# A change to a kernel

A Trainium2 kernel in raw Bass. Each change is traced through the code before it is run; then its result is given, and at the end why.

## The inputs

From the reference program:

~~~python
D_MODEL = 1024
BATCH = 1
SEQ = 2048
DEPTH = 1
N_MIXERS = 2
ATTN_HEADS = 16
ATTN_KV_HEADS = 2
ATTN_HEAD_DIM = 64
WINDOW = 128
BLOCK = 128
ATTN_QKV_WIDTH = (ATTN_HEADS + 2 * ATTN_KV_HEADS) * ATTN_HEAD_DIM
MLSTM_HEADS = 8
MLSTM_QK_DIM = 64
MLSTM_V_DIM = 128
CHUNK = 64
MLSTM_IN_WIDTH = MLSTM_HEADS * (2 * MLSTM_QK_DIM + 2 * MLSTM_V_DIM) + 2 * MLSTM_HEADS
D_FF = 2816
CONV_WIDTH = 3
PLE_DIM = 256
LN_EPS = 1e-5
ALPHA = (2.0 * DEPTH) ** 0.25
BETA = (8.0 * DEPTH) ** -0.25
kernel_name = "hybrid_swa_sink_mlstm_convffn_deepnorm"
N_ATTN_LAYERS = _n_layers_of(0)
N_MLSTM_LAYERS = _n_layers_of(1)
_drawn_inputs = setup_inputs
def setup_inputs(seed: int = 0) -> dict:
    key = jax.random.key(seed)
    ks = jax.random.split(key, 24)
    nrm = lambda k, shape: jax.random.normal(k, shape, jnp.float32)
    NA, NM = N_ATTN_LAYERS, N_MLSTM_LAYERS
    f_bias = jnp.broadcast_to(jnp.linspace(3.0, 6.0, MLSTM_HEADS, dtype=jnp.float32), (NM, MLSTM_HEADS))
    mlstm_b_gates = jnp.concatenate(
        [0.1 * nrm(ks[8], (NM, MLSTM_HEADS)), f_bias + 0.1 * nrm(ks[9], (NM, MLSTM_HEADS))], axis=-1)
    return {
        "x": nrm(ks[0], (BATCH, SEQ, D_MODEL)),
        "p": nrm(ks[1], (DEPTH, BATCH, SEQ, PLE_DIM)),
        "attn_w_qkv": nrm(ks[2], (NA, D_MODEL, ATTN_QKV_WIDTH)) * D_MODEL ** -0.5,
        "attn_b_qkv": 0.02 * nrm(ks[3], (NA, ATTN_QKV_WIDTH)),
        "attn_sinks": 0.5 * nrm(ks[4], (NA, ATTN_HEADS)),
        "attn_w_o": nrm(ks[5], (NA, ATTN_HEADS * ATTN_HEAD_DIM, D_MODEL)) * (ATTN_HEADS * ATTN_HEAD_DIM) ** -0.5 * BETA,
        "mlstm_w_in": nrm(ks[6], (NM, D_MODEL, MLSTM_IN_WIDTH)) * D_MODEL ** -0.5,
        "mlstm_b_gates": mlstm_b_gates,
        "mlstm_w_out": nrm(ks[7], (NM, MLSTM_HEADS * MLSTM_V_DIM, D_MODEL)) * (MLSTM_HEADS * MLSTM_V_DIM) ** -0.5 * BETA,
        "ln1_g": 1.0 + 0.02 * nrm(ks[10], (DEPTH, D_MODEL)),
        "ln1_b": 0.02 * nrm(ks[11], (DEPTH, D_MODEL)),
        "ffn_w_up": nrm(ks[12], (DEPTH, D_MODEL, 2 * D_FF)) * D_MODEL ** -0.5,
        "ffn_conv_w": nrm(ks[13], (DEPTH, CONV_WIDTH, 2 * D_FF)) * CONV_WIDTH ** -0.5,
        "ffn_conv_b": 0.02 * nrm(ks[14], (DEPTH, 2 * D_FF)),
        "ffn_w_down": nrm(ks[15], (DEPTH, D_FF, D_MODEL)) * D_FF ** -0.5 * BETA,
        "ple_w": nrm(ks[16], (DEPTH, PLE_DIM, D_MODEL)) * PLE_DIM ** -0.5,
        "ple_gate_w": nrm(ks[17], (DEPTH, D_MODEL, D_MODEL)) * D_MODEL ** -0.5,
        "ple_gate_b": 0.02 * nrm(ks[18], (DEPTH, D_MODEL)),
        "ln2_g": 1.0 + 0.02 * nrm(ks[19], (DEPTH, D_MODEL)),
        "ln2_b": 0.02 * nrm(ks[20], (DEPTH, D_MODEL)),
    }
def setup_inputs(seed=0):
    import zlib
    import numpy as np
    out = dict(_drawn_inputs(seed))
    spreads = {}
    factors = {'attn_b_qkv': 5.879,
     'attn_sinks': 5.822,
     'ln1_g': 2.987,
     'ln1_b': 2.894,
     'ffn_conv_b': 6.984,
     'ple_gate_b': 64.0,
     'ln2_g': 8.07,
     'ln2_b': 8.379}
    for name, (base, spread) in spreads.items():
        noise = np.random.default_rng([zlib.crc32(name.encode()), seed]).standard_normal(out[name].shape)
        drawn = base * np.exp(spread * noise) if base else spread * noise
        out[name] = __import__('jax').numpy.asarray(drawn.astype(out[name].dtype))
    for name, factor in factors.items():
        out[name] = (out[name] * factor).astype(out[name].dtype)
    return out
~~~

## The kernel

This version passes the check below. Parts that the changes do not touch are left out, as marked.

~~~python
from contextlib import ExitStack
import concourse.bass as bass
from concourse import mybir
F32 = mybir.dt.float32
F32R = mybir.dt.float32r
ALU = mybir.AluOpType
ACT = mybir.ActivationFunctionType
P = 128
SEQ, D = 2048, 1024
HEADS, KV, HD = 16, 2, 64
FF, PLE = 2816, 256
T = 1024
NCH = SEQ // T
TT = T // P
KT = D // P
HALF = 512
PAIRS = HEADS // KV
NF = FF // P
GROUPS = NF // 2
ALPHA = 2.0 ** 0.25
EPS = 1e-5
MASKED = -1e30
U_K, U_V, U_Q, U_O, U_P, U_G, U_F = 0, 1, 2, 10, 18, 20, 28
UNITS = U_F + 3 * NF
RAW_COUNT = (1 + 10 + (UNITS - 12) // 2, 1 + (UNITS - 12) // 2)
def build(nc, x, p, w_qkv, b_qkv, sinks, w_o, ln1_g, ln1_b, w_up, conv_w, conv_b, w_down,
# ... lines 27 to 36 left out
    with ExitStack() as ctx:
        base = 16512
        ctx.enter_context(nc.sbuf_tensor("arena", [P, (nc.sbuf_usable_end - base) // 4 - 16], F32))
        taken = [base]
        def at(name, shape, dt, offset):
            return nc.alloc_sbuf_tensor_at(name, shape, dt, offset=offset)
        def room(nbytes):
            o = taken[0]
            taken[0] += (nbytes + 31) // 32 * 32
            assert taken[0] <= nc.sbuf_usable_end
            return o
        def small(name, shape, dt=F32):
            n = 4
            for s in shape[1:]:
                n *= s
            return at(name, shape, dt, room(n))
# ... lines 53 to 75 left out
        y = at("y", [P, TT, D], F32, y0)
        logit = at("logit", [P, TT, 2, 2 * P], F32, y0)
        probT = at("probT", [P, 2, 2, 2, P], F32, y0 + 16384)
        qT = [at(f"qT{i}", [P, T], F32R, y0 + 20480 + 4096 * i) for i in range(2)]
        negdist = at("negdist", [P, 2 * P], F32, y0 + 28672)
        mask = at("mask", [P, 2, 2 * P], F32, y0 + 29696)
        rows = at("rows", [P, 3, P], F32, y0)
        raw0 = room(8192)
        raw = [at(f"raw{i}", [P, 1024], F32, raw0 + 4096 * i) for i in range(2)]
        q_tmp = at("q_tmp", [P, T], F32, raw0 + 4096)
        w01 = room(16384)
        kv0 = room(4 * 4 * (T + P))
        stride = 4 * (T + P)
        kT = [at(f"kT{i}", [P, T + P], F32R, kv0 + stride * i) for i in range(2)]
        v = at("v", [P, TT + 1, P], F32, kv0 + stride * 2)
        bias = at("bias", [P, 2, 2, 2 * P], F32, kv0 + stride * 3 + 4 * P)
        wplace = [(w01, w01 + 4096), (w01 + 8192, w01 + 12288),
                  (kv0 + 4 * P, kv0 + stride + 4 * P), (kv0 + 2 * stride + 4 * P, kv0 + 3 * stride + 4 * P)]
        wst = [[at(f"w{s}{'hl'[i]}", [P, 1024], F32R, wplace[s][i]) for i in range(2)] for s in range(4)]
        ident = small("ident", [P, P])
        cw = small("cw", [P, NF, 2, 4])
        cwt = small("cwt", [P, 2, 4])
        h_tail = small("h_tail", [P, NF, 2, 2])
        cols = small("cols", [P, 26])
        bq8 = small("bq8", [P, PAIRS])
        slopes = small("slopes", [P, PAIRS, 2])
        sink_b = small("sink_b", [P, 2, PAIRS])
        pslope = small("pslope", [P, 2])
        psink = small("psink", [P, 2])
        pnsink = small("pnsink", [P, 2])
        first = small("first", [P, 1])
        negm = small("negm", [P, TT, 2])
        den = small("den", [P, TT, 2])
        smx = small("smx", [P, TT, 2])
        esink = small("esink", [P, TT, 2])
        rden = small("rden", [P, TT, 2])
        stats = small("stats", [P, 2, 2, 6])
        mv = small("mv", [P, TT, 2])
        rstd = small("rstd", [P, TT, 1])
        mhalf = small("mhalf", [P, 1])
        nmr = small("nmr", [P, TT, 1])
        ps = [ctx.enter_context(nc.psum_tensor(f"ps{i}", [P, HALF], F32)) for i in range(8)]
        def sem(name):
            return ctx.enter_context(nc.semaphore(name))
        raw_in = [sem("raw_in0"), sem("raw_in1")]
        w_hi, w_lo, rows_done = sem("w_hi"), sem("w_lo"), sem("rows_done")
        waited = sem("waited")
        const_in, const_ok, turned, cols_ok = sem("const_in"), sem("const_ok"), sem("turned"), sem("cols_ok")
        x_in_ok = [sem("x_in_ok0"), sem("x_in_ok1")]
        x_turned, x_hi, x_lo = sem("x_turned"), sem("x_hi"), sem("x_lo")
        k_ps, k_sum, k_hi, k_lo = sem("k_ps"), sem("k_sum"), sem("k_hi"), sem("k_lo")
        v_ps, v_sum, v_turned, v_ok, masks_ok = sem("v_ps"), sem("v_sum"), sem("v_turned"), sem("v_ok"), sem("masks_ok")
        q_ps, q_sum, q_hi, q_lo = sem("q_ps"), sem("q_sum"), sem("q_hi"), sem("q_lo")
        qk_done, logits_ok, sink_arg, exp_done = sem("qk_done"), sem("logits_ok"), sem("sink_arg"), sem("exp_done")
        rden_ok, prob_ok, prob_turned = sem("rden_ok"), sem("prob_ok"), sem("prob_turned")
# ... lines 131 to 147 left out
        CREDIT = {"w_lo": 1, "up_ps": 3, "q_sum": 2, "q_lo": 2, "qk_done": 5, "logits_ok": 1,
                  "pv_done": 2, "o_lo": 2, "act_lo": 1, "h_ok": 4, "conv_done": 1, "down_ps": 1,
                  "down_acc": 4, "stored": 1}
        CR = CREDIT
        def raw_of(u):
            return 0 if u == 0 or 2 <= u <= 11 else (1 if u == 1 else (u + 1) % 2)
        def raw_turn(u):
            if u < 2:
                return 0
            if u <= 11:
                return u - 1
            return 11 + (u - 13) // 2 if raw_of(u) == 0 else 1 + (u - 12) // 2
        def slot_of(u):
            if u < U_O:
                return u % 2
            if u < U_P:
                return (u - U_O) % 4
            if u < U_F:
                return (u - U_P) % 4
            return (0, 1, 0, 1)[u - U_F] if u < U_F + 4 else (0, 1, 2, 3, 0, 1)[(u - U_F - 4) % 6] if u < UNITS - 2 \
                else 2 + u % 2
        def split(slot):
            return wst[slot]
        def as_k(w):
            return w[:, :].rearrange("p (k m) -> p k m", k=KT)
        def as_2(w):
            return w[:, :].rearrange("p (k n) -> p k n", k=2)
        def wait_apart(eng, s, value):
            eng.wait_ge(s, value)
            eng.sem_inc(waited, 1)
        def f32(ap):
            return ap.bitcast(F32)
        block = ctx.enter_context(nc.Block())
        @block.sync
        def _(sp):
            def stationary(u, wv, col, w_lo_least):
                r = raw_of(u)
                wait_apart(sp, w_lo, w_lo_least)
                d = as_k(raw[r])
                sp.dma_start(d[:, 0:4, :], wv[:, 0:4, bass.ds(col, P)]).then_inc(raw_in[r], 16)
                sp.dma_start(d[:, 4:8, :], wv[:, 4:8, bass.ds(col, P)]).then_inc(raw_in[r], 16)
            def queries(j, w_lo_least):
                wait_apart(sp, w_lo, w_lo_least)
                d = as_k(raw[0])
                for h in range(2):
                    sp.dma_start(d[:, :, h * HD:(h + 1) * HD],
                                 wqkv_v[:, :, bass.ds((j + h * PAIRS) * HD, HD)]).then_inc(raw_in[0], 16)
            def moving_rows(u, wv, k, h, w_lo_least):
                r = raw_of(u)
                wait_apart(sp, w_lo, w_lo_least)
                for i in range(2):
                    sp.dma_start(raw[r][:, i * HALF:(i + 1) * HALF],
                                 wv[:, k + i, h * HALF:(h + 1) * HALF]).then_inc(raw_in[r], 16)
            def out_rows(i, w_lo_least):
                r = raw_of(U_O + i)
                h, k = i // 4, 2 * (i % 4)
                wait_apart(sp, w_lo, w_lo_least)
                for a in range(2):
                    sp.dma_start(as_2(raw[r])[a * HD:(a + 1) * HD, :, :],
                                 wo_v[0, a, :, k:k + 2, h * HALF:(h + 1) * HALF]).then_inc(raw_in[r], 16)
            def down_rows(u, f, w_lo_least):
                r = raw_of(u)
                wait_apart(sp, w_lo, w_lo_least)
                for i in range(2):
                    sp.dma_start(raw[r][:, i * HALF:(i + 1) * HALF],
                                 wdn_v[:, f, i * HALF:(i + 1) * HALF]).then_inc(raw_in[r], 16)
            with sp.Fori(0, NCH) as c:
# ... lines 215 to 224 left out
                out_rows(1, n0 + U_O + 1)
                wait_apart(sp, q_lo, 2 * PAIRS * (c + 1) + CR["q_lo"])
                out_rows(2, n0 + U_V + 1)
                out_rows(3, n0 + U_O + 2)
                wait_apart(sp, q_ps, 2 * PAIRS * (c + 1))
                sp.dma_start(p_in[:, :, :], p_v[c, :, :, :]).then_inc(p_in_ok, 16)
                wait_apart(sp, pv_done, 8 * PAIRS * (c + 1) + CR["pv_done"])
                sp.dma_start(y[:, :, :], x_v[c, :, :, :]).then_inc(y_in, 16)
                out_rows(4, n0 + U_O + 3)
# ... lines 234 to 263 left out
        def _(pe):
# ... lines 265 to 268 left out
            def mm3(o, a, b, start, stop):
                pe.matmul(o, a[0], b[0], start=start, stop=False, skip_group_check=True)
                pe.matmul(o, a[0], b[1], start=False, stop=False, skip_group_check=True)
                return pe.matmul(o, a[1], b[0], start=False, stop=stop, skip_group_check=True)
# ... lines 273 to 276 left out
            def x_turn(c, n):
                h, k = n // 8, n % 8
                if k == 0:
                    pe.wait_ge(x_in_ok[h], (c + 1) * 16)
                if n >= 6:
                    pe.wait_ge(x_lo, c * 16 + n - 5)
                for i in range(4):
                    last = pe.transpose(ps[(4, 5, 6, 7, 0, 1)[n % 6]][:, i * P:(i + 1) * P],
                                        x_in[:, 4 * h + i, k * P:(k + 1) * P], ident[:, :])
                last.then_inc(x_turned, 1)
# ... lines 287 to 299 left out
            def project_v(c):
                w = split(slot_of(U_V))
                pe.wait_ge(w_lo, c * UNITS + U_V + 1 + CR["w_lo"])
                for h in range(2):
                    for k in range(KT):
                        last = mm3(ps[4 + h][:, :], [as_k(w[i])[:, k, :] for i in range(2)],
                                   [xT[i][:, k, h * HALF:(h + 1) * HALF] for i in range(2)], k == 0, k == KT - 1)
                    last.then_inc(v_ps, 1)
            def v_turn(c):
                for h in range(2):
                    pe.wait_ge(v_sum, c * 2 + h + 1)
                    for i in range(4):
                        last = pe.transpose(ps[6 + h][:, i * P:(i + 1) * P],
                                            v_tmp[:, (4 * h + i) * P:(4 * h + i + 1) * P], ident[:, :])
                    last.then_inc(v_turned, 1)
            def pair(c, j, par, q, qk, pv, other=None):
                J = c * PAIRS + j
                w = split((par + 1) % 2)
                for b in range(TT):
                    half, slot = b // 4, b % 2
                    if pv:
                        pe.wait_ge(prob_ok, (J - 1) * 8 + b + 1)
                        if b >= 2:
                            pe.wait_ge(probT_ok[slot], (J - 1) * 4 + b // 2)
                        for kt in range(2):
                            for h in range(2):
                                last = pe.transpose(ps[4 + slot][:, (2 * kt + h) * P:(2 * kt + h + 1) * P],
                                                    logit[:, b, h, kt * P:(kt + 1) * P], ident[:, :])
                        last.then_inc(prob_turned, 1)
                    if qk:
                        if b % 4 == 0:
                            pe.wait_ge(q_lo, J * 2 + half + 1 + CR["q_lo"])
                        pe.wait_ge(logits_ok, J * 8 + b + CR["logits_ok"])
                        for n, (a, e) in enumerate(((0, 0), (0, 1), (1, 0))):
                            for h in range(2):
                                last = pe.matmul(ps[h][:, 0:2 * P],
                                                 qT[a][h * HD:(h + 1) * HD, b * P:(b + 1) * P],
                                                 kT[e][h * HD:(h + 1) * HD, b * P:(b + 2) * P],
                                                 start=n == 0, stop=n == 2, skip_group_check=True)
                        last.then_inc(qk_done, 1)
                    if q:
                        if b == 0:
                            pe.wait_ge(w_lo, c * UNITS + U_Q + j + 2 + CR["w_lo"])
                        if b % 4 == 0:
                            pe.wait_ge(q_sum, (J + 1) * 2 + half - 1 + CR["q_sum"])
                        for k in (2 * (b % 4), 2 * (b % 4) + 1):
                            last = mm3(ps[2 + half][:, :], [as_k(w[i])[:, k, :] for i in range(2)],
                                       [xT[i][:, k, half * HALF:(half + 1) * HALF] for i in range(2)],
                                       k == 0, k == KT - 1)
                        if b % 4 == 3:
                            last.then_inc(q_ps, 1)
                    if other:
                        other(b)
                    if pv:
                        pe.wait_ge(probT_ok[slot], (J - 1) * 4 + b // 2 + 1)
                        if b % 4 == 0:
                            pe.wait_ge(o_lo, (J - 1) * 2 + half - 1 + CR["o_lo"])
                        for h in range(2):
                            for kt in range(2):
                                last = pe.matmul(ps[6 + half][h * HD:(h + 1) * HD, (b % 4) * P:(b % 4 + 1) * P],
                                                 v[:, b + kt, h * HD:(h + 1) * HD], probT[:, slot, kt, h, :],
                                                 start=kt == 0, stop=kt == 1, skip_group_check=True)
                        last.then_inc(pv_done, 1)
            def rows_part(c, u, lhs, kk, k, tiles, first, last_k, done, before=None):
                w = split(slot_of(u))
                for t in tiles:
                    if before:
                        before(t)
                    last = mm3(ps[t][:, :], [lhs[i][:, k, t * P:(t + 1) * P] for i in range(2)],
                               [as_2(w[i])[:, kk, :] for i in range(2)], first, last_k)
                    if last_k:
                        last.then_inc(done, 1)
                return last
            def rows_unit(c, u, lhs, k0, a, first, last_k, done, before=None, between=None):
                pe.wait_ge(w_lo, c * UNITS + u + 1 + CR["w_lo"])
                for kk in range(2):
                    if between:
                        between(k0 + kk)
                    last = rows_part(c, u, lhs, kk, k0 + kk, range(4 * a, 4 * a + 4), first and kk == 0,
                                     last_k and kk == 1, done, before if kk == 0 else None)
                if a == 1 and not last_k:
                    last.then_inc(rows_done, 1)
            def up(c, f, F):
                for a in range(2):
                    w = split(a)
                    pe.wait_ge(w_lo, f["w"] + a)
                    for h in range(2):
                        pe.wait_ge(h_ok, F * 4 + a * 2 + h - 3 + CR["h_ok"])
                        for k in range(KT):
                            last = mm3(ps[2 * a + h][:, :], [as_k(w[i])[:, k, :] for i in range(2)],
                                       [xT[i][:, k, h * HALF:(h + 1) * HALF] for i in range(2)],
                                       k == 0, k == KT - 1)
                        last.then_inc(up_ps, 1)
            def down(c, g, wl, last_group=False):
                pe.wait_ge(w_lo, wl)
                pe.wait_ge(act_lo, c * NF + g * 2 + 2 - last_group + CR["act_lo"])
                if last_group:
                    pe.wait_ge(act_half, c + 1)
                G = (c * GROUPS + g) * 16
                for n in range(16):
                    t, h = n // 2, n % 2
                    if last_group and n == 8:
                        pe.wait_ge(act_lo, (c + 1) * NF + CR["act_lo"])
                    pe.wait_ge(down_acc, G + n - 3 + CR["down_acc"])
                    for s in range(2):
                        w = split(2 + s)
                        last = mm3(ps[4 + n % 4][:, :], [act[i][:, s, t * P:(t + 1) * P] for i in range(2)],
                                   [w[i][:, h * HALF:(h + 1) * HALF] for i in range(2)], s == 0, s == 1)
                    last.then_inc(down_ps, 1)
            with pe.Fori(0, NCH) as c:
                pe.wait_ge(cols_ok, 3)
                pe.wait_ge(down_acc, c * GROUPS * 16 + CR["down_acc"])
                for n in range(8):
                    x_turn(c, n)
                project_k(c)
                pe.wait_ge(x_lo, (c + 1) * 16)
                project_v(c)
                pe.wait_ge(k_sum, (c + 1) * 2)
                pair(c, -1, 1, True, False, False)
                v_turn(c)
                pe.wait_ge(k_lo, (c + 1) * 2)
                pair(c, 0, 0, True, True, False)
                pe.wait_ge(v_ok, (c + 1) * 2)
                with pe.Fori(0, 3) as i:
                    pair(c, i * 2 + 1, 1, True, True, True)
                    pair(c, i * 2 + 2, 0, True, True, True)
                pair(c, 7, 1, False, True, True)
                pe.wait_ge(q_sum, (c + 1) * 2 * PAIRS + CR["q_sum"])
                pe.wait_ge(logits_ok, (c + 1) * 8 * PAIRS + CR["logits_ok"])
                pe.wait_ge(w_lo, c * UNITS + U_O + 2 + CR["w_lo"])
                def first_units(b):
                    k = b // 2
                    rows_part(c, U_O + k // 2, oT, k % 2, k, (2 * (b % 2), 2 * (b % 2) + 1), k == 0, False, wo_ps)
                pair(c, 8, 0, False, False, True, first_units)
                for i in range(2):
                    rows_unit(c, U_O + i, oT, 2 * i, 1, i == 0, False, wo_ps,
                              lambda t: pe.wait_ge(o_lo, (c + 1) * 2 * PAIRS + CR["o_lo"] - (t < 7)) if i == 0 else None)
                pe.wait_ge(o_lo, (c + 1) * 2 * PAIRS + CR["o_lo"])
                for a in range(2):
                    for i in range(2, 4):
                        rows_unit(c, U_O + i, oT, 2 * i, a, False, i == 3, wo_ps)
                for a in range(2):
                    for i in range(4):
                        rows_unit(c, U_O + 4 + i, oT, 2 * i, a, i == 0, i == 3, wo_ps,
                                  (lambda t: pe.wait_ge(wo_acc, c * 16 + t + 1)) if i == 0 else None)
                    if a == 0:
                        pe.wait_ge(p_in_ok, (c + 1) * 16)
                        for n in range(4):
                            k, h = n // 2, n % 2
                            pe.wait_ge(wo_acc, c * 16 + 8 + n + 1)
# ... lines 450 to 456 left out
                        def before(t):
                            if h == 0 and t >= 4:
                                pe.wait_ge(wo_acc, c * 16 + 8 + t + 1)
                            if h == 1:
                                pe.wait_ge(ple_ok, c * 16 + t + 1)
                        rows_unit(c, U_P + h, pT, 0, a, True, True, ple_ps, before)
                def x1_turn(n):
                    h, k = n // 8, n % 8
                    if n < 4:
                        pe.wait_ge(ple_ok, c * 16 + 12 + n + 1)
                    else:
                        pe.wait_ge(x1_sum, c * 16 + n - 3)
                    if k == 0:
                        pe.wait_ge(z_ok, c * 8 + 4 * h + 4)
                    for i in range(4):
                        last = pe.transpose(ps[4 + n % 4][:, i * P:(i + 1) * P],
                                            y[:, 4 * h + i, k * P:(k + 1) * P], ident[:, :])
                    last.then_inc(z_turned, 1)
                for n in range(4):
                    x1_turn(n)
                def turn_between(k):
                    if k > 0:
                        for n in ([3 + k] if k <= 4 else [2 * k - 2, 2 * k - 1]):
                            x1_turn(n)
                    pe.wait_ge(x1_lo, c * 16 + k + 1)
# ... lines 482 to 504 left out
                def group(g):
                    w = c * UNITS + (g - 1) * 6 + U_F + 4 + 1 + CR["w_lo"]
                    up(c, {"w": w}, c * NF + g * 2)
                    down(c, g - 1, w + 3)
                    up(c, {"w": w + 4}, c * NF + g * 2 + 1)
# ... lines 510 to 513 left out
        def _(sc):
# ... lines 515 to 521 left out
            sc.dma_start(rows[8:16, 2, :], ln1_b.rearrange("l (n q) -> (l n) q", q=P)).then_inc(const_in, 16)
            sc.dma_start(rows[16:24, 2, 0:HD], bq[0:PAIRS, :]).then_inc(const_in, 16)
            sc.dma_start(rows[16:24, 2, HD:P], bq[PAIRS:2 * PAIRS, :]).then_inc(const_in, 16)
            sc.dma_start(rows[24:25, 2, :], b_qkv[:, D:D + P]).then_inc(const_in, 16)
            sc.dma_start(rows[25:26, 2, :], b_qkv[:, D + P:D + 2 * P]).then_inc(const_in, 16)
            sc.dma_start(sink_b[:, :, :].rearrange("p a j -> p (a j)"), sinks[0, :].partition_broadcast(P)).then_inc(const_in, 16)
            sc.sem_inc(h_ok, CR["h_ok"])
            sc.sem_inc(stored, CR["stored"])
            def high(c, u, turn, freed):
                r = raw_of(u)
                sc.wait_ge(raw_in[r], (turn + 1) * 32)
                if freed is not None:
                    sc.wait_ge(*freed)
                sc.activation(split(slot_of(u))[0][:, :], raw[r][:, :], ACT.Copy).then_inc(w_hi, 1)
            def high_of(c, u, freed):
                high(c, u, c * RAW_COUNT[raw_of(u)] + raw_turn(u), freed)
            def up_used(F, a):
                return up_ps, F * 4 + a * 2 + 2 + CR["up_ps"]
            def down_used(G):
                return down_ps, (G + 1) * 16 + CR["down_ps"]
            def rows_used(c, u):
                if U_P <= u < U_G:
                    return ple_ps, c * 16 + (u - U_P + 1) * 8
                i, s, a = (u - U_O, wo_ps, 0) if u < U_P else (u - U_G, gate_ps, 6)
                return (s, c * 16 + (i // 4 + 1) * 8) if i % 4 == 3 else (rows_done, c * 12 + a + i - i // 4 + 1)
            def copy(o, i):
                return sc.activation(o, i, ACT.Copy)
            def pair(c, j, par, q, qk, pv):
                J = c * PAIRS + j
                for b in range(TT):
                    if pv and b == 4:
                        out_high(J - 1, j - 1, 0)
                    if pv and b % 2 == 1:
                        sc.wait_ge(prob_turned, (J - 1) * 8 + b + 1)
                        sc.wait_ge(pv_done, (J - 1) * 8 + b - 1 + CR["pv_done"])
                        copy(probT[:, 1, :, :, :].rearrange("p a h q -> p (a h q)"), ps[5][:, :]).then_inc(probT_ok[1], 1)
                    if b == 0 and pv:
                        exps(J - 1, TT - 1)
                    if b > 0 and qk:
                        exps(J, b - 1)
                    if b == 1 and qk:
                        q_high(J, 1)
                    if b == 5 and q:
                        q_high(J + 1, 0)
                    if b == 2 and qk:
                        sc.wait_ge(raw_in[0], (c * RAW_COUNT[0] + j + U_Q + 2) * 32)
                        sc.wait_ge(q_ps, (J + 1) * 2)
                        copy(split(par)[0][:, :], raw[0][:, :]).then_inc(w_hi, 1)
                if pv:
                    out_high(J - 1, j - 1, 1)
            def q_high(J, half):
                m = J * 2 + half
                sc.wait_ge(q_sum, m + 1 + CR["q_sum"])
                sc.wait_ge(qk_done, (J - 1) * 8 + half * 4 + 4 + CR["qk_done"])
                copy(qT[0][:, half * HALF:(half + 1) * HALF], q_tmp[:, half * HALF:(half + 1) * HALF]).then_inc(q_hi, 1)
            def out_high(J, j, g):
                sc.wait_ge(pv_done, J * 8 + 4 * g + 4 + CR["pv_done"])
                copy(oT[0][:, j, g * HALF:(g + 1) * HALF], ps[6 + g][:, :]).then_inc(o_hi, 1)
            def exps(J, b):
                sc.wait_ge(logits_ok, J * 8 + b + 1 + CR["logits_ok"])
                for h in range(2):
                    sc.activation(logit[:, b, h, :], logit[:, b, h, :], ACT.Exp, bias=negm[:, b, h:h + 1],
                                  scale=-1.0, accum_out=den[:, b, h:h + 1])
                if b % 2 == 1:
                    sc.wait_ge(sink_arg, J * 4 + b // 2 + 1)
                    sc.activation(esink[:, b - 1:b + 1, :], smx[:, b - 1:b + 1, :], ACT.Exp).then_inc(exp_done, 1)
            with sc.Fori(0, NCH) as c:
                high_of(c, U_K, up_used(c * NF - 1, 0))
                high_of(c, U_V, up_used(c * NF - 1, 1))
                for n in range(16):
                    h, k = n // 8, n % 8
                    sc.wait_ge(x_turned, c * 16 + n + 1)
                    copy(xT[0][:, k, h * HALF:(h + 1) * HALF], ps[(4, 5, 6, 7, 0, 1)[n % 6]][:, :]).then_inc(x_hi, 1)
                for h in range(2):
                    sc.wait_ge(k_sum, c * 2 + h + 1)
                    copy(kT[0][:, P + h * HALF:P + (h + 1) * HALF], k_tmp[:, h * HALF:(h + 1) * HALF]).then_inc(k_hi, 1)
                high_of(c, U_Q, (k_ps, (c + 1) * 2))
                high_of(c, U_Q + 1, (v_ps, (c + 1) * 2))
# ... lines 600 to 606 left out
                for i in range(2):
                    copy(kT[i][:, 0:P], f32(kT[i][:, T:T + P]))
                copy(v[:, 0, :], v[:, TT, :]).then_inc(kv_kept, 1)
                sc.wait_ge(kv_kept, c + 1)
                high_of(c, U_O + 2, None)
# ... lines 612 to 614 left out
                for n in range(4):
                    k, h = n // 2, n % 2
                    sc.wait_ge(p_turned, c * 4 + n + 1)
                    copy(pT[0][:, k, h * HALF:(h + 1) * HALF], ps[n][:, :]).then_inc(p_hi, 1)
                for u in (U_P, U_P + 1, U_G, U_G + 1):
                    high_of(c, u, rows_used(c, u - 4))
                for h in range(2):
                    for t in range(TT):
                        sc.wait_ge(ple_ps, c * 16 + h * 8 + t + 1)
                        copy(ple[:, t, h * HALF:(h + 1) * HALF], ps[t][:, :]).then_inc(ple_ok, 1)
                    high_of(c, U_G + 2 + h, rows_used(c, U_P + h))
                for n in range(16):
                    h, k = n // 8, n % 8
                    sc.wait_ge(x1_sum, c * 16 + n + 1)
                    copy(xT[0][:, k, h * HALF:(h + 1) * HALF], half_tmp[:, n % 2, :]).then_inc(x1_hi, 1)
                def sigmoids(h, a):
                    for t in range(4 * a, 4 * a + 4):
                        sc.wait_ge(gate_sum, c * 16 + h * 8 + t + 1)
                        sc.activation(gate[:, t, :], gate[:, t, :], ACT.Sigmoid).then_inc(gate_sig, 1)
# ... lines 634 to 642 left out
                def copy_h(F, a):
                    for h in range(2):
                        sc.wait_ge(up_ps, F * 4 + a * 2 + h + 1 + CR["up_ps"])
                        if a == 0 and h == 0:
                            sc.wait_ge(conv_done, F + CR["conv_done"])
                        copy(hb[:, a, 2 + h * HALF:2 + (h + 1) * HALF], ps[2 * a + h][:, :]).then_inc(h_ok, 1)
                def do_gelu(F):
                    sc.wait_ge(conv_g, F + 1)
                    sc.activation(gelu[:, :], conv[:, 0, :], ACT.Gelu_apprx_tanh).then_inc(gelu_ok, 1)
                def do_act(F, s, G):
                    sc.wait_ge(prod_ok, F + 1)
                    sc.wait_ge(down_ps, G * 16 + CR["down_ps"])
                    copy(act[0][:, s, :], prod[:, :]).then_inc(act_hi, 1)
                def ffn_high(g, i):
                    u = U_F + 4 + i
                    if i in (2, 3):
                        freed = down_used(c * GROUPS + g - 2)
                    else:
                        freed = up_used(c * NF + 2 * g - (1 if i < 2 else 0), i % 2)
                    high(c, u, c * RAW_COUNT[raw_of(u)] + raw_turn(u) + (g - 1) * 3, freed)
                F = c * NF
# ... lines 664 to 676 left out
                def group(g, last):
                    F = c * NF + g * 2
# ... lines 679 to 696 left out
                    else:
                        do_gelu(F + 1)
                        copy_h(F + 1, 1)
                        for s, ok, done in ((slice(0, HALF), prod_half, act_hi_half), (slice(HALF, T), prod_ok, act_hi)):
                            sc.wait_ge(ok, c + 1 if ok is prod_half else F + 2)
                            copy(act[0][:, 1, s], prod[:, s]).then_inc(done, 1)
                with sc.Fori(1, GROUPS - 1) as g:
                    group(g, False)
                group(GROUPS - 1, True)
                def store(t):
                    sc.wait_ge(ln2_ok, c * 8 + t + 1)
                    sc.dma_start(out_v[c, t, :, :], y[:, t, :]).then_inc(stored, 16)
# ... lines 709 to 716 left out
            sc.wait_ge(stored, NCH * TT * 16 + CR["stored"])
        @block.vector
        def _(ve):
            ve.sem_inc(q_sum, CR["q_sum"])
            ve.sem_inc(logits_ok, CR["logits_ok"])
            ve.sem_inc(o_lo, CR["o_lo"])
            ve.sem_inc(conv_done, CR["conv_done"])
            ve.sem_inc(down_acc, CR["down_acc"])
            def own():
                ve.drain()
            def copy(o, i):
                return ve.tensor_copy(o, i)
            ve.memset(first[:, :], MASKED)
            ve.memset(h_tail[:, :, :, :], 0.0)
            for i in range(PAIRS):
                for h in range(2):
                    ve.memset(slopes[:, i, h:h + 1], 2.0 ** (-8.0 * (i + h * PAIRS + 1) / HEADS))
            for i in range(2):
                ve.wait_ge(turned, i + 1)
                for a in range(2):
                    ve.tensor_copy(cw[:, :, :, 2 * i + a].rearrange("p f g -> p g f"),
                                   ps[i][:, 44 * a:44 * a + 44].rearrange("p (g f) -> p g f", g=2)).then_inc(cols_ok, 1 if a else 0) \
                        if a else ve.tensor_copy(cw[:, :, :, 2 * i + a].rearrange("p f g -> p g f"),
                                                 ps[i][:, 44 * a:44 * a + 44].rearrange("p (g f) -> p g f", g=2))
            ve.wait_ge(turned, 3)
            copy(cols[:, :], ps[2][:, 0:26]).then_inc(cols_ok, 1)
            own()
            ve.tensor_scalar(bq8[:, :], cols[:, 16:24], HD ** -0.5, None, ALU.mult)
            def q_add(J, j, half):
                m = J * 2 + half
                ve.wait_ge(q_lo, m - 1 + CR["q_lo"])
                ve.wait_ge(q_ps, m + 1)
                ve.tensor_scalar(q_tmp[:, half * HALF:(half + 1) * HALF], ps[2 + half][:, :], HD ** -0.5,
                                 bq8[:, bass.ds(j, 1)], ALU.mult, ALU.add).then_inc(q_sum, 1)
            def out_low(J, j, g):
                ve.wait_ge(o_hi, J * 2 + g + 1)
                ve.tensor_tensor(oT[1][:, j, g * HALF:(g + 1) * HALF], ps[6 + g][:, :],
                                 f32(oT[0][:, j, g * HALF:(g + 1) * HALF]), ALU.subtract).then_inc(o_lo, 1)
            def inverse(J, g):
                s = slice(2 * g, 2 * g + 2)
                ve.wait_ge(exp_done, J * 4 + g + 1)
                ve.tensor_tensor(den[:, s, :], den[:, s, :], esink[:, s, :], ALU.add)
                own()
                ve.reciprocal(rden[:, s, :], den[:, s, :]).then_inc(rden_ok, 1)
            def bias_of(j):
                own()
                copy(pslope[:, :], slopes[:, j, :])
                copy(psink[:, :], sink_b[:, :, j])
                own()
                ve.tensor_scalar(pnsink[:, :], psink[:, :], -1.0, None, ALU.mult)
                for a in range(2):
                    for h in range(2):
                        ve.scalar_tensor_tensor(bias[:, a, h, :], negdist[:, :], pslope[:, h:h + 1],
                                                mask[:, a, :], ALU.mult, ALU.add)
                own()
            def pair(c, j, par, q, qk, pv, pv2):
                J = c * PAIRS + j
                for b in range(TT):
                    slot = b % 2
                    if pv and slot == 0:
                        ve.wait_ge(prob_turned, (J - 1) * 8 + b + 1)
                        ve.wait_ge(pv_done, (J - 1) * 8 + b - 1 + CR["pv_done"])
                        copy(probT[:, 0, :, :, :].rearrange("p a h q -> p (a h q)"), ps[4][:, :]).then_inc(probT_ok[0], 1)
                    if pv2 and b == 0:
                        out_low(J - 2, j - 2, 1)
                    if pv and b == 4:
                        out_low(J - 1, j - 1, 0)
                    if qk:
                        wait_apart(ve, qk_done, J * 8 + b + 1 + CR["qk_done"])
                        for h in range(2):
                            last = ve.tensor_tensor_reduce(logit[:, b, h, :], ps[h][:, 0:2 * P],
                                                           bias[:, min(b, 1), h, :], -1.0, pnsink[:, h:h + 1],
                                                           ALU.add, ALU.min, negm[:, b, h:h + 1])
                        last.then_inc(logits_ok, 1)
                    if b == 0 and qk:
                        q_add(J, j, 1)
                    if b == 4 and q:
                        q_add(J + 1, j + 1, 0)
                    if pv and b == 1:
                        inverse(J - 1, 3)
                    if qk and b % 2 == 1:
                        if b > 1:
                            inverse(J, b // 2 - 1)
                        else:
                            own()
                        ve.tensor_tensor(smx[:, b - 1:b + 1, :], negm[:, b - 1:b + 1, :],
                                         psink[:, :].unsqueeze(1).to_broadcast([P, 2, 2]), ALU.add).then_inc(sink_arg, 1)
                if q:
                    bias_of(j + 1)
            def ln_stats(c, t):
                for h in range(2):
                    ve.bn_stats(stats[:, t % 2, h, :], y[:, t, h * HALF:(h + 1) * HALF])
                own()
                return ve.bn_aggr(mv[:, t, :], stats[:, t % 2, :, :])
            def conv_taps(a, o, n):
                ve.tensor_scalar(conv[:, a, o:o + n], hb[:, a, o + 2:o + n + 2], cwt[:, a, 2:3], cwt[:, a, 3:4],
                                 ALU.mult, ALU.add)
                for w in (1, 0):
                    own()
                    last = ve.scalar_tensor_tensor(conv[:, a, o:o + n], hb[:, a, o + w:o + n + w], cwt[:, a, w:w + 1],
                                                   conv[:, a, o:o + n], ALU.mult, ALU.add)
                return last
            def ffn_tile_last(c, F):
                copy(cwt[:, :, :], cw[:, NF - 1, :, :])
                copy(hb[:, :, 0:2], h_tail[:, NF - 1, :, :])
                own()
                ve.wait_ge(h_ok, F * 4 + 2 + CR["h_ok"])
                conv_taps(0, 0, T).then_inc(conv_g, 1)
                for h in range(2):
                    s = slice(h * HALF, (h + 1) * HALF)
                    ve.wait_ge(h_ok, F * 4 + 3 + h + CR["h_ok"])
                    conv_taps(1, h * HALF, HALF)
                    own()
                    if h == 0:
                        ve.wait_ge(gelu_ok, F + 1)
                        ve.wait_ge(act_lo, F + CR["act_lo"])
                    ve.tensor_tensor(prod[:, s], gelu[:, s], conv[:, 1, s], ALU.mult).then_inc(prod_ok if h else prod_half, 1)
                    if h:
                        copy(h_tail[:, NF - 1, :, :], hb[:, :, T:T + 2]).then_inc(conv_done, 1)
                        ve.wait_ge(act_hi, F + 1)
                    else:
# ... lines 838 to 840 left out
            def ffn_tile(c, f, F, between):
# ... lines 842 to 844 left out
                for a in range(2):
# ... lines 846 to 849 left out
                    else:
                        between(0, 2)
                copy(h_tail[:, f, :, :], hb[:, :, T:T + 2]).then_inc(conv_done, 1)
                own()
                ve.wait_ge(gelu_ok, F + 1)
                ve.wait_ge(act_lo, F + CR["act_lo"])
                ve.tensor_tensor(prod[:, :], gelu[:, :], conv[:, 1, :], ALU.mult).then_inc(prod_ok, 1)
                between(2, 16)
            with ve.Fori(0, NCH) as c:
# ... lines 859 to 864 left out
                for h in range(2):
                    s = slice(h * HALF, (h + 1) * HALF)
                    ve.wait_ge(k_ps, c * 2 + h + 1)
                    ve.tensor_scalar(k_tmp[:, s], ps[2 + h][:, :], cols[:, 24:25], None, ALU.add).then_inc(k_sum, 1)
                for h in range(2):
                    s = slice(h * HALF, (h + 1) * HALF)
# ... lines 871 to 873 left out
                for h in range(2):
                    ve.wait_ge(v_ps, c * 2 + h + 1)
                    ve.tensor_scalar(v_tmp[:, h * HALF:(h + 1) * HALF], ps[4 + h][:, :], cols[:, 25:26], None,
                                     ALU.add).then_inc(v_sum, 1)
                wait_apart(ve, masks_ok, (c + 1) * 5)
                pair(c, -1, 1, True, False, False, False)
                for h in range(2):
                    ve.wait_ge(v_turned, c * 2 + h + 1)
                    copy(v[:, 1 + 4 * h:5 + 4 * h, :].rearrange("p t d -> p (t d)"), ps[6 + h][:, :]).then_inc(v_ok, 1)
                pair(c, 0, 0, True, True, False, False)
                pair(c, 1, 1, True, True, True, False)
# ... lines 885 to 893 left out
                def residual(n):
                    h, t = n // 8, n % 8
                    s = slice(h * HALF, (h + 1) * HALF)
                    ve.wait_ge(wo_ps, c * 16 + n + 1)
                    ve.scalar_tensor_tensor(y[:, t, s], y[:, t, s], ALPHA, ps[t][:, :], ALU.mult,
                                            ALU.add).then_inc(wo_acc, 1)
                def norm(t):
                    ve.wait_ge(ln1_rstd, c * 8 + t + 1)
                    ve.tensor_scalar(y[:, t, :], y[:, t, :], mv[:, t, 0:1], rstd[:, t, :],
                                     ALU.subtract, ALU.mult).then_inc(z_ok, 1)
                def norms(a):
                    for t in range(4 * a, 4 * a + 4):
                        ln_stats(c, t).then_inc(ln1_var, 1)
                        if t > 4 * a:
                            norm(t - 1)
                    norm(4 * a + 3)
# ... lines 910 to 922 left out
                def x1_add(n):
                    ve.wait_ge(z_turned, c * 16 + n + 1)
                    if n >= 2:
                        ve.wait_ge(x1_lo, c * 16 + n - 1)
                    ve.tensor_scalar(half_tmp[:, n % 2, :], ps[4 + n % 4][:, :], cols[:, n % 8:n % 8 + 1],
                                     cols[:, 8 + n % 8:9 + n % 8], ALU.mult, ALU.add).then_inc(x1_sum, 1)
                x1_add(0)
                for n in range(16):
# ... lines 931 to 938 left out
                for h in range(2):
                    s = slice(h * HALF, (h + 1) * HALF)
                    for a in range(2):
                        tiles = range(4 * a, 4 * a + 4)
                        for t in tiles:
                            ve.wait_ge(gate_ps, c * 16 + h * 8 + t + 1)
                            ve.tensor_tensor(gate[:, t, :], ps[t][:, :], gate_bb[:, s], ALU.add).then_inc(gate_sum, 1)
                        for t in tiles:
                            ve.wait_ge(gate_sig, c * 16 + h * 8 + t + 1)
                            ve.tensor_tensor(gate[:, t, :], gate[:, t, :], ple[:, t, s], ALU.mult)
                        own()
                        for t in tiles:
                            ve.wait_ge(x1_rows, c * 8 + t + 1)
                            ve.scalar_tensor_tensor(y[:, t, s], y[:, t, s], ALPHA, gate[:, t, :],
                                                    ALU.mult, ALU.add).then_inc(gate_acc, 1)
                        own()
                def nothing(a, b):
                    pass
                def down_add(g):
                    def some(a, b):
                        for n in range(a, b):
                            t, h = n // 2, n % 2
                            s = slice(h * HALF, (h + 1) * HALF)
                            ve.wait_ge(down_ps, (c * GROUPS + g) * 16 + n + 1 + CR["down_ps"])
                            ve.tensor_tensor(y[:, t, s], y[:, t, s], ps[4 + n % 4][:, :], ALU.add).then_inc(down_acc, 1)
                    return some
                ffn_tile(c, 0, c * NF, nothing)
# ... lines 966 to 973 left out
                def scale(t):
                    ve.wait_ge(ln2_z, c * 8 + t + 1)
                    ve.tensor_tensor(y[:, t, :], y[:, t, :], g2_b[:, :], ALU.mult).then_inc(ln2_scaled, 1)
# ... lines 977 to 984 left out
        def _(gp):
# ... lines 986 to 997 left out
            def low_of(c, u):
                r, w = raw_of(u), split(slot_of(u))
                gp.wait_ge(w_hi, c * UNITS + u + 1)
                gp.tensor_tensor(w[1][:, :], raw[r][:, :], f32(w[0][:, :]), ALU.subtract).then_inc(w_lo, 1)
            def q_low(J, half):
                s = slice(half * HALF, (half + 1) * HALF)
                gp.wait_ge(q_hi, J * 2 + half + 1)
                gp.tensor_tensor(qT[1][:, s], q_tmp[:, s], f32(qT[0][:, s]), ALU.subtract).then_inc(q_lo, 1)
            def inverse_deviation(c, t, var_ok):
                wait_apart(gp, var_ok, c * 8 + t + 1)
                gp.tensor_scalar(rstd[:, t, :], mv[:, t, 1:2], EPS, None, ALU.add)
                gp.drain()
                return gp.tensor_tensor(rstd[:, t, :], rstd[:, t, :], mhalf[:, :], ALU.pow)
            def normalise(J, g):
                gp.wait_ge(rden_ok, J * 4 + g + 1)
                for b in (2 * g, 2 * g + 1):
                    gp.tensor_tensor(logit[:, b, :, :], logit[:, b, :, :],
                                     rden[:, b, :].unsqueeze(2).to_broadcast([P, 2, 2 * P]), ALU.mult).then_inc(prob_ok, 1)
            def pair(c, j, par, q, qk, pv):
                J = c * PAIRS + j
                if pv:
                    normalise(J - 1, 3)
                if qk:
                    q_low(J, 1)
                if qk:
                    w = split(par)
                    gp.wait_ge(w_hi, c * UNITS + U_Q + j + 3)
                    gp.tensor_tensor(w[1][:, :], raw[0][:, :], f32(w[0][:, :]), ALU.subtract).then_inc(w_lo, 1)
                    normalise(J, 0)
                if q:
                    q_low(J + 1, 0)
                if qk:
                    normalise(J, 1)
                    normalise(J, 2)
            with gp.Fori(0, NCH) as c:
# ... lines 1033 to 1076 left out
                def act_low(F, s):
                    gp.wait_ge(act_hi, F + 1)
                    gp.tensor_tensor(act[1][:, s, :], prod[:, :], f32(act[0][:, s, :]), ALU.subtract).then_inc(act_lo, 1)
                def ffn_low(g, i):
                    u = U_F + 4 + i
                    w = split(slot_of(u))
                    gp.wait_ge(w_hi, c * UNITS + U_F + 4 + (g - 1) * 6 + i + 1)
                    gp.tensor_tensor(w[1][:, :], raw[raw_of(u)][:, :], f32(w[0][:, :]), ALU.subtract).then_inc(w_lo, 1)
                F = c * NF
# ... lines 1086 to 1091 left out
                def group(g, last):
                    F = c * NF + g * 2
                    for i in range(2, 6):
                        ffn_low(g, i)
                    act_low(F, 0)
                    if last:
                        low_of(c, UNITS - 2)
                        low_of(c, UNITS - 1)
                    else:
                        ffn_low(g + 1, 0)
                        ffn_low(g + 1, 1)
                        act_low(F + 1, 1)
# ... lines 1104 to 1106 left out
                def shift(t):
                    gp.wait_ge(ln2_scaled, c * 8 + t + 1)
                    gp.tensor_tensor(y[:, t, :], y[:, t, :], b2_b[:, :], ALU.add).then_inc(ln2_ok, 1)
# ... lines 1110 to 1117 left out
_INS = ["x", "p", "attn_w_qkv", "attn_b_qkv", "attn_sinks", "attn_w_o", "ln1_g", "ln1_b", "ffn_w_up", "ffn_conv_w",
        "ffn_conv_b", "ffn_w_down", "ple_w", "ple_gate_w", "ple_gate_b", "ln2_g", "ln2_b"]
def kernel(**inputs):
# ... lines 1121 to 1125 left out
    for name in _INS:
        a = np.ascontiguousarray(inputs[name])
        arrays[f"in_{name}"] = a
        args.append(nc.dram_tensor(f"in_{name}", a.shape, mybir.dt.from_np(a.dtype), kind="ExternalInput").ap())
    args.append(nc.dram_tensor("result", (1, SEQ, D), F32, kind="ExternalOutput").ap())
# ... lines 1131 to 1134 left out
~~~

## The check

Each version is built for the chip and then run in the instruction-level simulator with its race detector on. The run must end, and the outputs must be finite and agree with the reference within bounds. A version can fail by a data race, a semaphore race, a deadlock, NaN or inf, wrong values, a read of memory that it has not written, or a refusal by the build. The simulator fills memory that was never written with NaN and refuses most reads of bytes that still belong to an earlier tile.

## Change 1, to the kernel above

~~~diff
--- before.py
+++ after.py
@@ -100,7 +100,8 @@
         bq8 = small("bq8", [P, PAIRS])
         slopes = small("slopes", [P, PAIRS, 2])
         sink_b = small("sink_b", [P, 2, PAIRS])
-        pslope = small("pslope", [P, 2])
+        nslope = small("nslope", [P, 2])
+        nsink_b = small("nsink_b", [P, 2, PAIRS])
         psink = small("psink", [P, 2])
         pnsink = small("pnsink", [P, 2])
         first = small("first", [P, 1])
@@ -419,7 +420,7 @@
                 v_turn(c)
                 pe.wait_ge(k_lo, (c + 1) * 2)
                 pair(c, 0, 0, True, True, False)
-                pe.wait_ge(v_ok, (c + 1) * 2)
+                wait_apart(pe, v_ok, (c + 1) * 2)
                 with pe.Fori(0, 3) as i:
                     pair(c, i * 2 + 1, 1, True, True, True)
                     pair(c, i * 2 + 2, 0, True, True, True)
@@ -741,6 +742,7 @@
             ve.wait_ge(turned, 3)
             copy(cols[:, :], ps[2][:, 0:26]).then_inc(cols_ok, 1)
             own()
+            ve.tensor_scalar(nsink_b[:, :, :], sink_b[:, :, :], -1.0, None, ALU.mult)
             ve.tensor_scalar(bq8[:, :], cols[:, 16:24], HD ** -0.5, None, ALU.mult)
             def q_add(J, j, half):
                 m = J * 2 + half
@@ -758,16 +760,19 @@
                 ve.tensor_tensor(den[:, s, :], den[:, s, :], esink[:, s, :], ALU.add)
                 own()
                 ve.reciprocal(rden[:, s, :], den[:, s, :]).then_inc(rden_ok, 1)
-            def bias_of(j):
+            def bias_first(j):
+                copy(nslope[:, :], slopes[:, j, :])
                 own()
-                copy(pslope[:, :], slopes[:, j, :])
+                for h in range(2):
+                    ve.scalar_tensor_tensor(bias[:, 0, h, :], negdist[:, :], nslope[:, h:h + 1],
+                                            mask[:, 0, :], ALU.mult, ALU.add)
+            def bias_rest(j):
+                own()
                 copy(psink[:, :], sink_b[:, :, j])
-                own()
-                ve.tensor_scalar(pnsink[:, :], psink[:, :], -1.0, None, ALU.mult)
-                for a in range(2):
-                    for h in range(2):
-                        ve.scalar_tensor_tensor(bias[:, a, h, :], negdist[:, :], pslope[:, h:h + 1],
-                                                mask[:, a, :], ALU.mult, ALU.add)
+                copy(pnsink[:, :], nsink_b[:, :, j])
+                for h in range(2):
+                    ve.scalar_tensor_tensor(bias[:, 1, h, :], negdist[:, :], nslope[:, h:h + 1],
+                                            mask[:, 1, :], ALU.mult, ALU.add)
                 own()
             def pair(c, j, par, q, qk, pv, pv2):
                 J = c * PAIRS + j
@@ -777,8 +782,6 @@
                         ve.wait_ge(prob_turned, (J - 1) * 8 + b + 1)
                         ve.wait_ge(pv_done, (J - 1) * 8 + b - 1 + CR["pv_done"])
                         copy(probT[:, 0, :, :, :].rearrange("p a h q -> p (a h q)"), ps[4][:, :]).then_inc(probT_ok[0], 1)
-                    if pv2 and b == 0:
-                        out_low(J - 2, j - 2, 1)
                     if pv and b == 4:
                         out_low(J - 1, j - 1, 0)
                     if qk:
@@ -790,8 +793,12 @@
                         last.then_inc(logits_ok, 1)
                     if b == 0 and qk:
                         q_add(J, j, 1)
+                    if pv2 and b == 0:
+                        out_low(J - 2, j - 2, 1)
                     if b == 4 and q:
                         q_add(J + 1, j + 1, 0)
+                    if b == 2 and q:
+                        bias_first(j + 1)
                     if pv and b == 1:
                         inverse(J - 1, 3)
                     if qk and b % 2 == 1:
@@ -802,7 +809,7 @@
                         ve.tensor_tensor(smx[:, b - 1:b + 1, :], negm[:, b - 1:b + 1, :],
                                          psink[:, :].unsqueeze(1).to_broadcast([P, 2, 2]), ALU.add).then_inc(sink_arg, 1)
                 if q:
-                    bias_of(j + 1)
+                    bias_rest(j + 1)
             def ln_stats(c, t):
                 for h in range(2):
                     ve.bn_stats(stats[:, t % 2, h, :], y[:, t, h * HALF:(h + 1) * HALF])
~~~

### Trace

1. The diff in order.
 - SBUF smalls: `pslope` [P,2] becomes `nslope` [P,2]; new `nsink_b` [P,2,8], 64 bytes more per partition.
 - PE: the `v_ok` wait at `(c + 1) * 2` becomes `wait_apart`, adding `sem_inc(waited, 1)`.
 - Vector prologue: `nsink_b` is computed from `sink_b`.
 - `bias_of` splits into `bias_first` (`nslope`, `bias[:, 0]`) and `bias_rest` (`psink`, `pnsink`, `bias[:, 1]`).
 - `out_low(J - 2, j - 2, 1)` moves behind the logits of b = 0 and behind `q_add(J, j, 1)`; it touches bank ps[7], `o_hi`, `o_lo`.
 - `bias_first(j + 1)` runs at b == 2, `bias_rest(j + 1)` at the pair's end.

2. Space and names. `nslope` has the old size. `nsink_b` is 2*8*4 = 64 bytes, a multiple of 32. The total cannot be formed because `room` calls are left out, and the growth is tiny. The printed code uses `pslope` only inside the removed `bias_of`, so no stale name is visible.

3. Is `sink_b` present when the prologue reads it? Its DMA increments `const_in`, as do the DMAs of `rows[8:26, 2, :]` just before it. Vector reads it after `ve.wait_ge(turned, 3)`, and `turned` follows the PE transposes of `rows`; that PE wait is in left-out lines. All these DMAs share one semaphore. The Trainium skill's DMA page says that DMAs finish independently and that a partial count does not tell which have landed. A sound wait for the last rows must therefore be the full count, which includes `sink_b`. This inference closes the question as far as the print allows. Operands are SBUF fp32, one input and an immediate, legal on Vector.

4. `nsink_b` to its first reader. It is written once before the loop, and `bias_rest(0)` starts with `own()` before `copy(pnsink[:, :], nsink_b[:, :, j])`. The drain stands between. The value is -sink for the pair and both heads, with the same strided shape as `sink_b[:, :, j]`.

5. `bias_first` by hand, pair j = 0 (q and qk true).
 - b = 0 reads `bias[:, min(0,1)]` = `bias[:, 0]`; b = 1 to 7 read `bias[:, 1]`.
 - At b = 2, after its logits, `nslope` takes slopes of 1, `own()` drains, and `bias[:, 0]` is overwritten. Could b = 0's reads still be in flight? The `own()` between closes it, and b = 3 to 7 never read `bias[:, 0]`.
 - `nslope` itself: the previous reader is `bias_rest(0)`, whose last line is `own()`. The read-after-write inside `bias_first` has its own drain.
 - Next reader of `bias[:, 0]` is pair 1, b = 0, behind both drains of `bias_rest(1)`.

6. `bias_rest` by hand at the end of pair 0. Its `own()` follows b = 7's read of `pnsink` and of `psink` (by `smx`), so both may be rewritten. `pnsink` no longer depends on `psink`, so the removed middle drain has nothing left to protect. `bias[:, 1]` reads `nslope`, written at b = 2. The final `own()` precedes pair 1's reads. Slopes and sinks both belong to j + 1 = 1. The sign of `nslope` is unchanged: it is a plain copy of `slopes`, so the formula is the same despite the name.

7. First trip, pair -1, and chunk 1. `bias_first(0)` reads `negdist` and `mask`; `wait_apart(ve, masks_ok, (c + 1) * 5)` stands before pair -1. `bias` occupies kv0 + 3*4608 + 512, exactly the low part of weight slot 3. Could the earlier write hit weights of chunk 0 still being read by the last `down`? Vector has already waited `v_ps` to `c * 2 + 2` = 4 in chunk 1. PE issues those matmuls after the last `down`, and the Trainium skill's TensorE page says matmuls complete in program order. The old place added only `q_add`'s waits, not needed here.
 In pair 6, `bias_first(7)` and `bias_rest(7)` run; pair 7 has q false, so none runs while slot 3 is being refilled for U_O + 3.

8. Drains lost elsewhere. At b = 1 `smx` reads `negm` behind `own()`; at b = 3, 5, 7 the `own()` inside `inverse` serves. These lines are untouched. `bias_first` adds one drain and takes away none from that path.

9. Moving `out_low`: can PE need it before it can run? PE waits `o_lo >= (J - 1) * 2 + half - 1 + 2`. At b = 0 that is 2J - 1, supplied by `out_low(J - 2, ., 0)` in Vector's pair J - 1 at b = 4. At b = 4 it is 2J, supplied by the moved call: 2 + (J-2)*2 + 2 = 2J. For J = 2: 3, then 4.
 Before the moved call Vector waits `qk_done >= 8J + 6`, from PE pair J, b = 0. PE reaches it needing `prob_ok`, `q_lo` and `logits_ok >= 8J + 1`, none of which comes from the moved call. `q_add(J, ., 1)` needs `q_ps >= 2J + 2`, issued at b = 7 of PE's pair J - 1, and `q_lo >= 2J + 2`, from `q_low(J - 1, 1)`. In pair J - 1 PE needs `o_lo` at most 2J - 2, already given. No cycle.

10. Bank ps[7] while the read is delayed. PE overwrites ps[7] in pair J from b = 4, behind `o_lo >= 2J`. Scalar's read precedes `o_hi`, which `out_low` still awaits. No conflict. In pair 8, `first_units` uses ps[0] to ps[3], and the calls with qk false still reach `out_low` at b == 0. The Vector calls after pair 1 are left out; the condition in `pair` is the same `pv2 and b == 0`.

11. PE's `wait_apart(pe, v_ok, ...)`. `wait_apart` is defined in the outer scope. The wait value is 2, then 4, unchanged, and the sequencer runs the following `sem_inc` and loop in order. `waited` is incremented by SP, Vector and GpSimd already, and no printed line waits on it, so an extra count can satisfy nothing.

12. Weighing. No printed line yields a failure. The riskiest new access is the mid-pair rewrite of `bias[:, 0]`, closed by `own()` in `bias_first` and by `min(b, 1)`. Second is the earlier read of `sink_b`, resting on the shared `const_in` count with its waiting line unseen. The forecast is a pass, with small doubt for that line.

Verdict before the run: it passes the check (chance of passing: 90 in 100).

### Result

The version passed the check.

## Why change 1 passed

A near version failed with a data race:

~~~text
RaceCondition: Single-core race (core 0)
READ(pnsink_106) without proper synchronization with prior op WRITE(pnsink_106) which is DVE instruction #54, but this READ is only synchronized with DVE instructions through #53.
Prior Instruction I-5236 : DVE TensorScalarPtr out=[dt.float32@pnsink_106_set:[[2, 128], [1, 2]]] in=[dt.float32@psink_105_set:[[2, 128], [1, 2]], -1] op0=AluOpType.mult reverse0=False op1=AluOpType.bypass reverse1=False apply_transpose=False is_tensor_scalar_addr=False is_scalar_tensor_tensor=False is_tensor_tensor_scan=False negate_second_output=False 
[cut]
~~~

From that version to this one:

~~~diff
--- before.py
+++ after.py
@@ -102,4 +102,5 @@
         sink_b = small("sink_b", [P, 2, PAIRS])
         nslope = small("nslope", [P, 2])
+        nsink_b = small("nsink_b", [P, 2, PAIRS])
         psink = small("psink", [P, 2])
         pnsink = small("pnsink", [P, 2])
@@ -420,5 +421,5 @@
                 pe.wait_ge(k_lo, (c + 1) * 2)
                 pair(c, 0, 0, True, True, False)
-                pe.wait_ge(v_ok, (c + 1) * 2)
+                wait_apart(pe, v_ok, (c + 1) * 2)
                 with pe.Fori(0, 3) as i:
                     pair(c, i * 2 + 1, 1, True, True, True)
@@ -742,4 +743,5 @@
             copy(cols[:, :], ps[2][:, 0:26]).then_inc(cols_ok, 1)
             own()
+            ve.tensor_scalar(nsink_b[:, :, :], sink_b[:, :, :], -1.0, None, ALU.mult)
             ve.tensor_scalar(bq8[:, :], cols[:, 16:24], HD ** -0.5, None, ALU.mult)
             def q_add(J, j, half):
@@ -768,9 +770,9 @@
                 own()
                 copy(psink[:, :], sink_b[:, :, j])
+                copy(pnsink[:, :], nsink_b[:, :, j])
                 for h in range(2):
                     ve.scalar_tensor_tensor(bias[:, 1, h, :], negdist[:, :], nslope[:, h:h + 1],
                                             mask[:, 1, :], ALU.mult, ALU.add)
                 own()
-                ve.tensor_scalar(pnsink[:, :], psink[:, :], -1.0, None, ALU.mult)
             def pair(c, j, par, q, qk, pv, pv2):
                 J = c * PAIRS + j
@@ -781,6 +783,4 @@
                         ve.wait_ge(pv_done, (J - 1) * 8 + b - 1 + CR["pv_done"])
                         copy(probT[:, 0, :, :, :].rearrange("p a h q -> p (a h q)"), ps[4][:, :]).then_inc(probT_ok[0], 1)
-                    if pv2 and b == 0:
-                        out_low(J - 2, j - 2, 1)
                     if pv and b == 4:
                         out_low(J - 1, j - 1, 0)
@@ -794,4 +794,6 @@
                     if b == 0 and qk:
                         q_add(J, j, 1)
+                    if pv2 and b == 0:
+                        out_low(J - 2, j - 2, 1)
                     if b == 4 and q:
                         q_add(J + 1, j + 1, 0)
~~~

It passes because every rewritten scalar and bias row has a drain before its next reader. The place most easily broken is `pnsink`. `bias_rest` writes it with `copy(pnsink[:, :], nsink_b[:, :, j])`, and the next pair reads it at b = 0 as `pnsink[:, h:h + 1]` in `tensor_tensor_reduce`. The closing `own()` of `bias_rest` stands between them.

The near version computed `pnsink` from `psink` after that `own()`. Its message names this TensorScalarPtr, DVE instruction #54, and a READ ordered only through #53. The message cuts off the reader; it is likely the next pair's `tensor_tensor_reduce`. No `own()` stands on that path, and `qk_done` does not follow from the multiply.

Precomputing `nsink_b` removes the dependence on `psink`, so both copies can sit side by side ahead of the final drain.

The deciding rule comes from the message: program order on the Vector engine does not order a read after a write. The Trainium skill's VectorE page agrees, and measured stale scalar operands. It also says one intervening Vector op removes the staleness. Other Vector ops, such as the `probT` or `v` copy, sit on printed paths here, so chip harm in the near version is unclear and not run.

The trace in hindsight. The forecast was right. Step 6 decided it: "The final `own()` precedes pair 1's reads", together with the finding that `pnsink` no longer depends on `psink`. Step 12 ranked the `bias[:, 0]` rewrite as riskiest, while the near run points to `pnsink`. The recounts hold: 2J - 1, 2J, 8J + 6 and 2J + 2 in step 9, and the 512-byte offset past kv0 + 3*4608 in step 7. Step 3 rested on an unseen wait on `const_in`; the simulator pass settles that doubt for the simulator only. Steps 7 and 10 relied partly on Vector calls after pair 1 that are left out.

To carry over. When per-pair scalar setup on the Vector engine is split or moved, check that a drain, or a semaphore wait that follows from the write's completion, stands between the last write of each scalar and its first read in the next pair.
